# A change to a kernel

A Trainium2 kernel in raw Bass for eight cores. Each change is traced through the code before it is run; then its result is given, and at the end why.

## The inputs

From the reference program:

~~~python
D_MODEL = 1024
BATCH = 32
SEQ = 2048
DEPTH = 1
DEC_BATCH = 8
DEC_SEQ = 2048
PAST_LEN = 128
MLA_HEADS = 8
QK_NOPE = 128
QK_ROPE = 64
QK_HEAD = QK_NOPE + QK_ROPE
V_HEAD = 128
Q_LORA = 256
KV_LORA = 256
ROPE_THETA = 10000.0
Q_BLOCK = 128
CONV_DIM = 512
CONV_WIDTH = 31
D_FF = 4 * D_MODEL
EPS = 1e-6
IN_COLS = Q_LORA + KV_LORA + QK_ROPE + 2 * CONV_DIM + 2 * D_MODEL
SPLITS = [Q_LORA, Q_LORA + KV_LORA, Q_LORA + KV_LORA + QK_ROPE, Q_LORA + KV_LORA + QK_ROPE + 2 * CONV_DIM]
kernel_name = "gated_mla_conformer_encoder"
def setup_inputs(seed: int = 0) -> dict:
    key = jax.random.key(seed)
    ks = jax.random.split(key, 20)
    def w(k, shape, fan_in):
        return jax.random.normal(k, shape, jnp.float32) * (fan_in ** -0.5)
    def gain(k, shape):
        return 1.0 + 0.05 * jax.random.normal(k, shape, jnp.float32)
    def bias(k, shape):
        return 0.01 * jax.random.normal(k, shape, jnp.float32)
    L = DEPTH
    return {
        "x_prompt": jax.random.normal(ks[0], (BATCH, SEQ, D_MODEL), jnp.float32),
        "x_sample": jax.random.normal(ks[1], (DEC_BATCH, DEC_SEQ, D_MODEL), jnp.float32),
        "g_mix": gain(ks[2], (L, D_MODEL)),
        "w_in": w(ks[3], (L, D_MODEL, IN_COLS), D_MODEL),
        "g_q_lat": gain(ks[4], (L, Q_LORA)),
        "w_uq": w(ks[5], (L, Q_LORA, MLA_HEADS * QK_HEAD), Q_LORA),
        "g_kv_lat": gain(ks[6], (L, KV_LORA)),
        "w_ukv": w(ks[7], (L, KV_LORA, MLA_HEADS * (QK_NOPE + V_HEAD)), KV_LORA),
        "g_qk_q": gain(ks[8], (L, QK_HEAD)),
        "g_qk_k": gain(ks[9], (L, QK_HEAD)),
        "w_o_attn": w(ks[10], (L, MLA_HEADS * V_HEAD, D_MODEL), MLA_HEADS * V_HEAD),
        "w_dw": w(ks[11], (L, CONV_WIDTH, 1, CONV_DIM), CONV_WIDTH),
        "b_dw": bias(ks[12], (L, CONV_DIM)),
        "g_conv_ln": gain(ks[13], (L, CONV_DIM)),
        "b_conv_ln": bias(ks[14], (L, CONV_DIM)),
        "w_o_conv": w(ks[15], (L, CONV_DIM, D_MODEL), CONV_DIM),
        "w_out": w(ks[16], (L, D_MODEL, D_MODEL), D_MODEL),
        "g_ffn": gain(ks[17], (L, D_MODEL)),
        "w_ff1": w(ks[18], (L, D_MODEL, D_FF), D_MODEL),
        "w_ff2": w(ks[19], (L, D_FF, D_MODEL), D_FF),
    }
~~~

## The kernel

This version passes the check below. Parts that the changes do not touch are left out, as marked.

~~~python
import numpy as np
from contextlib import ExitStack
import concourse.bass as bass
import concourse.mybir as mybir
from concourse.bass_utils import run_bass_kernel_spmd
F32 = mybir.dt.float32
BF16 = mybir.dt.bfloat16
AF = mybir.ActivationFunctionType
ALU = mybir.AluOpType
D = 1024
H = 8
QKH = 192
QL = 256
KVL = 256
CD = 512
CW = 31
DFF = 4096
EPS = 1e-6
INC = 3648
QB = 512
NCORES = 8
RING = 3
RECIP_ACT = True
QUAD = None
def _dsize(dt):
    return mybir.dt.size(dt)
class Op:
    __slots__ = ("eng", "fn", "waits", "sig", "sigval", "dma_key", "dma_val")
class Sched:
    ENGS = ("pe", "act", "dve", "pool", "sp")
    def __init__(self, nc, es, tag):
        self.nc = nc
        self.es = es
        self.tag = tag
        self.streams = {e: [] for e in self.ENGS}
        self.recs = {}
        self.dma_cnt = {}
        self.nops = 0
# ... lines 39 to 57 left out
    def _scan(self, reg, is_write, deps, eng=None):
        name, lo, hi, p0, p1 = reg
        rr = name == "psum"
        for r in self.recs.get(name, ()):
            if r[0] < hi and lo < r[1] and r[2] < p1 and p0 < r[3]:
                if is_write or r[5] or (rr and r[4].eng != eng):
                    kind = "raw" if (r[5] and not is_write) else "other"
                    prev = deps.get(r[4])
                    if prev is None or kind == "raw":
                        deps[r[4]] = kind
    def _record(self, reg, op, is_write):
        name, lo, hi, p0, p1 = reg
        lst = self.recs.setdefault(name, [])
        if is_write:
            lst[:] = [r for r in lst if not (lo <= r[0] and r[1] <= hi and p0 <= r[2] and r[3] <= p1)]
        else:
            lst[:] = [r for r in lst if not (not r[5] and r[4].eng == op.eng and r[4].dma_key is None
                                             and op.dma_key is None
                                             and r[0] == lo and r[1] == hi and r[2] == p0 and r[3] == p1)]
        lst.append((lo, hi, p0, p1, op, is_write))
    def add(self, eng, fn, reads=(), writes=(), dma_key=None):
        op = Op()
        op.eng = eng
        op.fn = fn
        op.sig = False
        op.sigval = 0
        op.dma_key = dma_key
        op.dma_val = 0
        rregs = [g for g in (self.region(a) for a in reads) if g is not None]
        wregs = [g for g in (self.region(a) for a in writes) if g is not None]
        deps = {}
        for g in rregs:
            self._scan(g, False, deps, eng)
        for g in wregs:
            self._scan(g, True, deps, eng)
        waits = []
        for p, kind in deps.items():
            if p.dma_key is not None:
                waits.append(("dma", p.dma_key, 16 * self.dma_cnt[p.dma_key]))
            else:
                if p.eng == eng and eng == "pe":
                    continue
                p.sig = True
                waits.append(("eng", p))
        op.waits = waits
        for g in rregs:
            self._record(g, op, False)
        for g in wregs:
            self._record(g, op, True)
        if dma_key is not None:
            self.dma_cnt[dma_key] = self.dma_cnt.get(dma_key, 0) + 1
            op.dma_val = 16 * self.dma_cnt[dma_key]
        self.streams[eng].append(op)
        self.nops += 1
        return op
    def mm(self, out, lhsT, rhs, start, stop):
        self.add("pe", lambda e: e.matmul(out, lhsT=lhsT, rhs=rhs, start=start, stop=stop),
                 reads=[lhsT, rhs], writes=[out])
    def tr(self, out, in_, ident):
        self.add("pe", lambda e: e.transpose(out=out, in_=in_, identity=ident),
                 reads=[in_, ident], writes=[out])
    def act(self, out, in_, func, scale=1.0, bias=0.0, accum=None):
        reads = [in_]
        if not isinstance(scale, (int, float)):
            reads.append(scale)
        if not isinstance(bias, (int, float)):
            reads.append(bias)
        writes = [out] + ([accum] if accum is not None else [])
        kw = {}
        if accum is not None:
            kw["accum_out"] = accum
        self.add("act", lambda e: e.activation(out=out, in_=in_, func=func, scale=scale, bias=bias, **kw),
                 reads=reads, writes=writes)
    def rsqrt_act(self, out, in_, scale, eps):
        self.act(out, in_, AF.Ln, scale=scale, bias=eps)
        self.act(out, out, AF.Exp, scale=-0.5)
    def ts(self, eng, out, in0, s1, op0, s2=None, op1=None):
        reads = [in0]
        if not isinstance(s1, (int, float)):
            reads.append(s1)
        if s2 is not None and not isinstance(s2, (int, float)):
            reads.append(s2)
        kw = {}
        if op1 is not None:
            kw["op1"] = op1
        self.add(eng, lambda e: e.tensor_scalar(out=out, in0=in0, scalar1=s1, scalar2=s2, op0=op0, **kw),
                 reads=reads, writes=[out])
    def tt(self, eng, out, in0, in1, op):
        self.add(eng, lambda e: e.tensor_tensor(out=out, in0=in0, in1=in1, op=op),
                 reads=[in0, in1], writes=[out])
    def stt(self, out, in0, scalar, in1, op0, op1):
        reads = [in0, in1]
        if not isinstance(scalar, (int, float)):
            reads.append(scalar)
        self.add("dve", lambda e: e.scalar_tensor_tensor(out=out, in0=in0, scalar=scalar, in1=in1, op0=op0, op1=op1),
                 reads=reads, writes=[out])
    def copy(self, eng, out, in_):
        if eng == "act":
            self.add("act", lambda e: e.activation(out=out, in_=in_, func=AF.Copy), reads=[in_], writes=[out])
        else:
            self.add(eng, lambda e: e.tensor_copy(out=out, in_=in_), reads=[in_], writes=[out])
    def recip(self, out, in_, on_dve=False):
        if RECIP_ACT and not on_dve:
            self.act(out, in_, AF.Ln)
            self.act(out, out, AF.Exp, scale=-1.0)
        else:
            self.add("dve", lambda e: e.reciprocal(out=out, in_=in_), reads=[in_], writes=[out])
    def memset(self, eng, out, val):
        self.add(eng, lambda e: e.memset(out, val), writes=[out])
    def dma(self, out, in_, key, reads=(), writes=(), slow=False):
        kw = {"allow_slow_non_contiguous": True} if slow else {}
        self.add("sp", lambda e: e.dma_start(out=out, in_=in_, **kw), reads=reads, writes=writes, dma_key=key)
    def final_wait(self):
        op = Op()
        op.eng = "sp"
        op.fn = None
        op.sig = False
        op.sigval = 0
        op.dma_key = None
        op.dma_val = 0
        op.waits = [("dma", k, 16 * c) for k, c in self.dma_cnt.items()]
        self.streams["sp"].append(op)
    def emit(self):
        nc = self.nc
        es = self.es
        esem = {e: es.enter_context(nc.semaphore(f"{self.tag}_e_{e}")) for e in self.ENGS if e != "sp"}
        dsem = {}
        for i, k in enumerate(self.dma_cnt):
            dsem[k] = es.enter_context(nc.semaphore(f"{self.tag}_d{i}"))
        for e, ops in self.streams.items():
            n = 0
            for op in ops:
                if op.dma_key is None and op.sig:
                    n += 1
                    op.sigval = n
        def run(ename, eng):
            waited = {}
            for op in self.streams[ename]:
                for w in op.waits:
                    if w[0] == "dma":
                        sem, val, sid = dsem[w[1]], w[2], ("d", w[1])
                    else:
                        p = w[1]
                        sem, val, sid = esem[p.eng], p.sigval, ("e", p.eng)
                    if val > waited.get(sid, 0):
                        eng.wait_ge(sem, val)
                        waited[sid] = val
                if op.fn is None:
                    continue
                inst = op.fn(eng)
                if op.dma_key is not None:
                    inst.then_inc(dsem[op.dma_key], 16)
                elif op.sig:
                    inst.then_inc(esem[ename], 1)
        with nc.Block() as block:
            @block.tensor
            def _(e):
                run("pe", e)
            @block.scalar
            def _(e):
                run("act", e)
            @block.vector
            def _(e):
                run("dve", e)
            @block.gpsimd
            def _(e):
                run("pool", e)
            @block.sync
            def _(e):
                run("sp", e)
class BufPool:
    def __init__(self, items):
        self.free = list(items)
    def get(self):
        assert self.free, "buffer pool exhausted (emission-order bug)"
        return self.free.pop(0)
    def put(self, x):
        self.free.append(x)
    def take(self, x):
        for i, f in enumerate(self.free):
            if f is x:
                return self.free.pop(i)
        raise AssertionError("requested buffer not free (emission-order bug)")
class WStream:
    def __init__(self, sch, ring, units):
        self.sch = sch
        self.ring = ring
        self.units = units
        self.R = ring.shape[1]
        self.freeslots = list(range(self.R))
        self.next_load = 0
        self.next_get = 0
        self.loaded = {}
    def _pump(self):
        while self.freeslots and self.next_load < len(self.units):
            s = self.freeslots.pop(0)
            src = self.units[self.next_load]
            n = src.shape[1]
            self.sch.dma(out=self.ring[:, s, 0:n], in_=src, key=("w", s), writes=[self.ring[:, s, :]])
            self.loaded[self.next_load] = s
            self.next_load += 1
    def get(self):
        self._pump()
        i = self.next_get
        self.next_get += 1
        assert i in self.loaded, "weight ring too small for simultaneous units"
        s = self.loaded[i]
        return (i, self.ring[:, s, :])
    def done(self, h):
        s = self.loaded.pop(h[0])
        self.freeslots.append(s)
        self._pump()
def build_program(nseq, S, debug=(), stop=None):
    NT = S // 128
    NB = S // QB
    assert S % QB == 0
    nc = bass.Bass("TRN2", target_bir_lowering=False)
    def din(name, shape):
        return nc.dram_tensor(name, list(shape), F32, kind="ExternalInput").ap()
# ... lines 277 to 297 left out
    y_d = nc.dram_tensor("y", [nseq, S, D], F32, kind="ExternalOutput").ap()
    def scr(name, shape, dt=BF16):
        return nc.dram_tensor(name, list(shape), dt, kind="Internal").ap()
# ... lines 301 to 312 left out
    with ExitStack() as es:
        E = es.enter_context
        NSTG = 6
        stg = E(nc.sbuf_tensor("stg", [128, NSTG, 4096], F32))
        stb = E(nc.sbuf_tensor("stb", [128, NSTG, 4096], BF16))
        gc = E(nc.sbuf_tensor("gc", [128, 20], F32))
        tcs = E(nc.sbuf_tensor("tcs", [128, 2, NT, 64], F32))
        gro = E(nc.sbuf_tensor("gro", [128, 4, 64], F32))
        tqk = E(nc.sbuf_tensor("tqk", [128, 2, NT, 2, 64], F32))
        sch = Sched(nc, es, "p")
        sch.dma(out=gc[:, 0:8], in_=g_mix.rearrange("(k p) -> p k", p=128), key="gc", writes=[gc[:]], slow=True)
        sch.dma(out=gc[:, 8:16], in_=g_ffn.rearrange("(k p) -> p k", p=128), key="gc", writes=[gc[:]], slow=True)
        sch.dma(out=gc[:, 16:18], in_=g_q_lat.rearrange("(k p) -> p k", p=128), key="gc", writes=[gc[:]], slow=True)
        sch.dma(out=gc[:, 18:20], in_=g_kv_lat.rearrange("(k p) -> p k", p=128), key="gc", writes=[gc[:]], slow=True)
        sch.dma(out=tcs[:, 0, :, :], in_=cos_d.rearrange("(n p) d -> p n d", p=128), key="tc0", writes=[tcs[:, 0, :, :]])
        sch.dma(out=tcs[:, 1, :, :], in_=sin_d.rearrange("(n p) d -> p n d", p=128), key="tc1", writes=[tcs[:, 1, :, :]])
# ... lines 329 to 338 left out
        preps = []
        def prep(src, ncols, scale, stores, src_view=None):
            i = cnt[0] % NSTG
            cnt[0] += 1
            ceng = ("act", "dve", "act", "pool")[cnt[0] % 4]
            def do_load():
                dst = stg[:, i, 0:ncols] if src_view is None else src_view(stg[:, i, 0:ncols])
                sch.dma(out=dst, in_=src, key=("stg", i), writes=[stg[:, i, :]])
            def do_cast_store():
                if scale is not None:
                    sch.ts("dve", stb[:, i, 0:ncols], stg[:, i, 0:ncols], scale, ALU.mult)
                else:
                    sch.copy(ceng, stb[:, i, 0:ncols], stg[:, i, 0:ncols])
                for sv, dv in stores(stb[:, i, 0:ncols]):
                    sch.dma(out=dv, in_=sv, key=("stb", i), reads=[stb[:, i, :]])
# ... lines 354 to 358 left out
            def st_win(v, k=k):
                out = [(v[:, 0:256], sQ1[:, k * 256:(k + 1) * 256]),
                       (v[:, 256:576], sA1[:, k * 320:(k + 1) * 320])]
                for g in range(2):
                    for u in range(2):
                        out.append((v[:, 576 + g * 512 + u * 256:576 + g * 512 + (u + 1) * 256].rearrange("p (j n) -> p j n", j=2),
                                    sA2v[:, u, :, g, k, :]))
                for g in range(2):
                    out.append((v[:, 1600 + g * 1024:1600 + (g + 1) * 1024].rearrange("p (c n) -> p c n", n=128),
                                sMv[:, :, 12 + 8 * g + k, :]))
                return out
# ... lines 370 to 374 left out
            def st_ukv(v, k=k):
                v4 = v.rearrange("p (h g n) -> p h g n", h=8, g=2)
                d4 = sA3[:, k * 2048:(k + 1) * 2048].rearrange("p (g h n) -> p g h n", g=2, h=8)
                return [(v4[:, :, g, :], d4[:, g, :, :]) for g in range(2)]
# ... lines 379 to 396 left out
        ahead = NSTG - 1
        for idx in range(len(preps) + ahead):
            if idx < len(preps):
                preps[idx][0]()
            if idx >= ahead:
# ... lines 402 to 404 left out
    with ExitStack() as es:
        E = es.enter_context
        def sb(name, shape, dt):
            return E(nc.sbuf_tensor(name, list(shape), dt))
        KTn = sb("KTn", [128, 8, S], BF16)
        KTr = sb("KTr", [128, 2, S], BF16)
        Vt = sb("Vt", [128, NT, 1024], BF16)
        uT = sb("uT", [128, 4, S + 32], BF16)
        rk = sb("rk", [128, NT, 8], F32)
        wring = sb("wring", [128, RING, 4096], BF16)
        big = sb("big", [128, 16384], BF16)
        xT = sb("xT", [128, 8, QB], BF16)
        x1buf = sb("x1buf", [128, 4, 1024], F32)
        xn = sb("xn", [128, 2, 1024], BF16)
        latn = sb("latn", [128, 4, 256], BF16)
        latT = sb("latT", [128, 2, QB], BF16)
        tb = sb("tb", [128, 2048], BF16)
        qr = sb("qr", [128, 8, 64], BF16)
        krd = sb("krd", [128, 4, 128], BF16)
        tabs = sb("tabs", [128, 4, 2, 64], F32)
        gm = sb("gm", [128, 4, QB], F32)
        gsb = gm[:, 0:2, :]
        mtmp = gm[:, 2:4, :]
        cacc = gm
        psm = sb("psm", [128, 4, QB], BF16) if QUAD else None
        qlT_all = sb("qlT_all", [128, 2, S], BF16)
        latq = sb("latq", [128, 4, 256], BF16)
        rc = tb[:, 0:1024].bitcast(F32)
        lnT = sb("lnT", [128, 2, 512], BF16)
        junk = lnT[:, :, :].rearrange("p a n -> p (a n)")
        st = sb("st", [128, 256], F32)
        cst = sb("cst", [128, 64], F32)
        wdc = sb("wdc", [128, 4, CW], F32)
        ident = sb("ident", [128, 128], BF16)
        identf = sb("identf", [128, 128], F32)
        ones = sb("ones", [128, 128], BF16)
        psum = E(nc.psum_tensor("psum", [128, 8, 512], F32))
        hT = big[:, :].rearrange("p (k n) -> p k n", n=QB)
        QTn = big[:, 0:4096].rearrange("p (h n) -> p h n", n=QB)
        QTr = big[:, 4096:6144].rearrange("p (h n) -> p h n", n=QB)
        pring_v = big[:, 6144:10240].rearrange("p (h n) -> p h n", n=QB)
        attnT = big[:, 10240:14336].rearrange("p (h n) -> p h n", n=QB)
        uact = big[:, 14336:16384].rearrange("p (h n) -> p h n", n=QB)
        mT = QTn
        ss4 = st[:, 0:4]
        tmp4 = st[:, 4:8]
        rs4 = st[:, 8:12]
        ssQA = st[:, 216:224]
        tmpQA = st[:, 224:232]
        rsQA = st[:, 232:240]
        ssQ = ssQA[:, 0:4]
        ssA = ssQA[:, 4:8]
        rsQ = rsQA[:, 0:4]
        rsA = rsQA[:, 4:8]
        sskpe = st[:, 24:28]
        ssk = st[:, 32:64].rearrange("p (t h) -> p t h", h=8)
        zk = st[:, 64:96].rearrange("p (t h) -> p t h", h=8)
        ssq = st[:, 96:128].rearrange("p (t h) -> p t h", h=8)
        tmpq = st[:, 128:160].rearrange("p (t h) -> p t h", h=8)
        rq = st[:, 160:192].rearrange("p (t h) -> p t h", h=8)
        lsum = st[:, 192:196]
        lssq = st[:, 196:200]
        lmean = st[:, 200:204]
        lmsq = st[:, 204:208]
        lvar = st[:, 208:212]
        lrs = st[:, 212:216]
        mhalf = cst[:, 0:32]
        gqn = cst[:, 32:33]
        gkn = cst[:, 33:34]
        gln = cst[:, 36:40]
        bln = cst[:, 40:44]
        bdw = cst[:, 44:48]
        sch = Sched(nc, es, "m")
        pbank = [psum[:, i, :] for i in range(8)]
        ps = BufPool(pbank)
        pring = BufPool([pring_v[:, i, :] for i in range(8)])
        units = []
        for s in range(nseq):
            for b in range(NB):
                units += [sQ1, sA1, sA2[0], sA2[1], sA3]
            for b in range(NB):
                units += [sQ2] + [sM[c] for c in range(8)] + [sO[0], sO[1]]
                units += [sF1[u] for u in range(8)] + [sF2[u] for u in range(8)]
        W = WStream(sch, wring, units)
        def dbg(name, ap, dt=None):
            if name not in debug or name in dbg_out:
                return
            dt = dt or ap.dtype
            t = nc.dram_tensor("dbg_" + name, list(ap.shape), dt, kind="ExternalOutput").ap()
            dbg_out[name] = t
            sch.dma(out=t, in_=ap, key="dbg", reads=[ap])
        sch.memset("pool", ident[:], 0.0)
        sch.add("pool", lambda e: e.affine_select(out=ident[:], in_=ident[:], compare_op=ALU.not_equal, fill=1.0,
                                                  base=0, pattern=[[-1, 128]], channel_multiplier=1),
                reads=[ident[:]], writes=[ident[:]])
        sch.memset("pool", identf[:], 0.0)
        sch.add("pool", lambda e: e.affine_select(out=identf[:], in_=identf[:], compare_op=ALU.not_equal, fill=1.0,
                                                  base=0, pattern=[[-1, 128]], channel_multiplier=1),
                reads=[identf[:]], writes=[identf[:]])
        sch.memset("pool", ones[:], 1.0)
        sch.memset("pool", cst[:, 0:32], -0.5)
        sch.memset("pool", uT[:], 0.0)
        sch.memset("pool", KTr[:], 0.0)
        sch.dma(out=cst[:, 32:33], in_=g_qk_q[0:128].rearrange("(p o) -> p o", o=1), key="cst", writes=[cst[:, 32:64]], slow=True)
        sch.dma(out=cst[:, 33:34], in_=g_qk_k[0:128].rearrange("(p o) -> p o", o=1), key="cst", writes=[cst[:, 32:64]], slow=True)
        sch.dma(out=cst[:, 36:40], in_=g_conv_ln.rearrange("(i p) -> p i", p=128), key="cst", writes=[cst[:, 32:64]], slow=True)
        sch.dma(out=cst[:, 40:44], in_=b_conv_ln.rearrange("(i p) -> p i", p=128), key="cst", writes=[cst[:, 32:64]], slow=True)
        sch.dma(out=cst[:, 44:48], in_=b_dw.rearrange("(i p) -> p i", p=128), key="cst", writes=[cst[:, 32:64]], slow=True)
        wdr = mtmp[0:CW, 0, :]
        sch.dma(out=wdr, in_=w_dw, key="wdr", writes=[wdr])
        bk = ps.get()
        for i in range(4):
            sch.tr(bk[:, i * CW:(i + 1) * CW], mtmp[0:CW, 0, i * 128:(i + 1) * 128], identf[0:CW, 0:CW])
        sch.copy("dve", wdc[:], bk[:, 0:4 * CW].rearrange("p (i j) -> p i j", i=4))
        ps.put(bk)
        def load_x(s, b):
            for t in range(4):
                r0 = b * QB + t * 128
                sch.dma(out=x1buf[:, t, :], in_=x_d[s, r0:r0 + 128, :], key=("x", t), writes=[x1buf[:, t, :]])
        def norm_stats():
            for t in range(4):
                sch.act(junk[:, :], x1buf[:, t, :], AF.Square, accum=ss4[:, t:t + 1])
            sch.rsqrt_act(rs4, ss4, 1.0 / D, EPS)
        def norm_stats_tile(t):
            sch.act(junk[:, :], x1buf[:, t, :], AF.Square, accum=ss4[:, t:t + 1])
            sch.rsqrt_act(rs4[:, t:t + 1], ss4[:, t:t + 1], 1.0 / D, EPS)
        def norm_tile(t):
            i = t % 2
            sch.ts("dve", xn[:, i, :], x1buf[:, t, :], rs4[:, t:t + 1], ALU.mult)
            bT = ps.get()
            bTb = bT.bitcast(BF16)
            for k in range(8):
                sch.tr(bTb[:, k * 128:(k + 1) * 128], xn[:, i, k * 128:(k + 1) * 128], ident[:])
            sch.copy("act" if t % 2 else "dve", xT[:, :, t * 128:(t + 1) * 128],
                     bTb.rearrange("p (k n) -> p k n", n=128))
            ps.put(bT)
        def norm_T():
            norm_stats()
            for t in range(4):
                norm_tile(t)
        def phaseA(s, b):
            tok0 = b * QB
            sch.dma(out=tabs[:], in_=sTK[:, b * 4:(b + 1) * 4, :, :], key="tab", writes=[tabs[:]])
            has_next = b + 1 < NB
# ... lines 549 to 557 left out
            for t in range(4):
                bk = ps.get()
                banks.append(bk)
                xs = xT[:, :, t * 128:(t + 1) * 128]
                for k in range(8):
                    sch.mm(bk[:, 0:256], xs[:, k, :], wQ1[1][:, k * 256:(k + 1) * 256], k == 0, k == 7)
                for k in range(8):
                    sch.mm(bk[:, 256:512], xs[:, k, :], wA1[1][:, k * 320:k * 320 + 256], k == 0, k == 7)
                for k in range(8):
                    sch.mm(bky[:, t * 64:(t + 1) * 64], xs[:, k, :], wA1[1][:, k * 320 + 256:(k + 1) * 320], k == 0, k == 7)
                sch.act(junk[:, 0:256], bk[:, 0:256], AF.Square, accum=ssQ[:, t:t + 1])
                sch.act(junk[:, 256:512], bk[:, 256:512], AF.Square, accum=ssA[:, t:t + 1])
                sch.act(junk[:, 512:576], bky[:, t * 64:(t + 1) * 64], AF.Square, accum=sskpe[:, t:t + 1])
            W.done(wQ1)
            W.done(wA1)
            sch.rsqrt_act(rsQA, ssQA, 1.0 / KVL, EPS)
            t1 = mtmp[:, 0, 0:256].rearrange("p (t d) -> p t d", d=64)
            t2 = mtmp[:, 0, 256:512].rearrange("p (t d) -> p t d", d=64)
            ky4 = bky[:, 0:256].rearrange("p (t d) -> p t d", d=64)
            sch.tt("dve", t1, ky4, tabs[:, :, 0, :], ALU.mult)
            sch.tt("dve", t2[:, :, 0:32], ky4[:, :, 32:64], tabs[:, :, 1, 0:32], ALU.mult)
            sch.tt("dve", t2[:, :, 32:64], ky4[:, :, 0:32], tabs[:, :, 1, 32:64], ALU.mult)
            ps.put(bky)
            krd4 = krd[:, :, :].rearrange("p t (r d) -> p t r d", r=2)
            sch.tt("dve", krd4[:, :, 0, :], t1, t2, ALU.add)
            sch.tt("dve", krd4[:, :, 1, :], t1, t2, ALU.add)
            for t in range(4):
                bk = banks[t]
                sch.ts("dve", latn[:, t, :], bk[:, 256:512], rsA[:, t:t + 1], ALU.mult)
                sch.ts("dve", latq[:, t, :], bk[:, 0:256], rsQ[:, t:t + 1], ALU.mult)
                ps.put(bk)
            def conv_pair(wA2, j, i):
                ba = ps.get()
                bg = ps.get()
                for k in range(8):
                    o = ((j * 2 + 1) * 8 + k) * 128
                    sch.mm(bg[:, :], wA2[1][:, o:o + 128], xT[:, k, :], k == 0, k == 7)
                for k in range(8):
                    o = ((j * 2 + 0) * 8 + k) * 128
                    sch.mm(ba[:, :], wA2[1][:, o:o + 128], xT[:, k, :], k == 0, k == 7)
                sch.act(gsb[:, j, :], bg[:, :], AF.Sigmoid)
                sch.tt("dve", uT[:, i, 16 + tok0:16 + tok0 + QB], ba[:, :], gsb[:, j, :], ALU.mult)
                ps.put(ba)
                ps.put(bg)
            def lat_T(t):
                bT = ps.get()
                bTb = bT.bitcast(BF16)
                sch.tr(bTb[:, 0:128], latn[:, t, 0:128], ident[:])
                sch.tr(bTb[:, 128:256], latn[:, t, 128:256], ident[:])
                sch.tr(bTb[:, 256:384], krd[:, t, :], ident[:])
                sch.tr(bTb[:, 384:512], latq[:, t, 0:128], ident[:])
                sch.tr(bTb[:, 512:640], latq[:, t, 128:256], ident[:])
                sch.copy("act", latT[:, :, t * 128:(t + 1) * 128], bTb[:, 0:256].rearrange("p (c n) -> p c n", n=128))
                sch.copy("act", KTr[0:64, 0, tok0 + t * 128:tok0 + (t + 1) * 128], bTb[0:64, 256:384])
                sch.copy("act", KTr[64:128, 1, tok0 + t * 128:tok0 + (t + 1) * 128], bTb[64:128, 256:384])
                sch.copy("dve", qlT_all[:, :, tok0 + t * 128:tok0 + (t + 1) * 128],
                         bTb[:, 384:640].rearrange("p (c n) -> p c n", n=128))
                ps.put(bT)
            wA2a = W.get()
# ... lines 617 to 625 left out
            def kv_front(t):
                tile = b * 4 + t
                bks = [ps.get(), ps.get()]
                bvs = [ps.get(), ps.get()]
                for hf in range(2):
                    for c in range(2):
                        sch.mm(bks[hf][:, :], latT[:, c, t * 128:(t + 1) * 128],
                               wA3[1][:, c * 2048 + hf * 512:c * 2048 + (hf + 1) * 512], c == 0, c == 1)
                for hf in range(2):
                    for c in range(2):
                        sch.mm(bvs[hf][:, :], latT[:, c, t * 128:(t + 1) * 128],
# ... lines 637 to 641 left out
                for hf in range(2):
                    sch.copy("dve", tb[:, o + hf * 512:o + (hf + 1) * 512], bks[hf][:, :])
                    sch.copy("act", Vt[:, tile, hf * 512:(hf + 1) * 512], bvs[hf][:, :])
                for x in bks + bvs:
                    ps.put(x)
            def kv_back(t):
                o = (t % 2) * 1024
                bT = ps.get()
                bTb = bT.bitcast(BF16)
                for h in range(8):
                    sch.tr(bTb[:, h * 128:(h + 1) * 128], tb[:, o + h * 128:o + (h + 1) * 128], ident[:])
                sch.ts("dve", KTn[:, :, tok0 + t * 128:tok0 + (t + 1) * 128],
                       bTb.rearrange("p (h n) -> p h n", n=128), gkn, ALU.mult)
                ps.put(bT)
            conv_pair(wA2b, 0, 2)
# ... lines 657 to 670 left out
                norm_tile(3)
                if b + 2 < NB:
                    load_x(s, b + 2)
            kv_front(3)
            kv_back(2)
            kv_back(3)
            W.done(wA3)
            for t in range(4):
                sch.ts("dve", zk[:, t, :], ssk[:, t, :], sskpe[:, t:t + 1], ALU.add, QKH * EPS, ALU.add)
            sch.rsqrt_act(rk[:, b * 4:(b + 1) * 4, :], zk, 1.0, 0.0)
        def phaseBC(s, b):
            tok0 = b * QB
            sch.dma(out=tabs[:], in_=sTQ[:, b * 4:(b + 1) * 4, :, :], key="tab", writes=[tabs[:]])
            wQ2 = W.get()
            tb3 = tb[:, 0:1536].rearrange("p (h d) -> p h d", d=QKH)
            xnf = xn[:, :, :].rearrange("p a n -> p (a n)").bitcast(F32)
            t1 = xnf[:, 0:512].rearrange("p (h d) -> p h d", d=64)
            t2 = xnf[:, 512:1024].rearrange("p (h d) -> p h d", d=64)
            qb = {}
            qsets = [(0, 1, 2), (3, 4, 5)]
            conv_ops = [(j, i) for j in range(CW) for i in range(4)]
            conv_pos = [0]
            def conv_emit(nmax):
                while nmax > 0 and conv_pos[0] < len(conv_ops):
                    j, i = conv_ops[conv_pos[0]]
                    conv_pos[0] += 1
                    nmax -= 1
                    src = uT[:, i, tok0 + j + 1:tok0 + j + 1 + QB]
                    if j == 0:
                        sch.ts("dve", cacc[:, i, :], src, wdc[:, i, 0:1], ALU.mult, bdw[:, i:i + 1], ALU.add)
                    else:
                        sch.stt(cacc[:, i, :], src, wdc[:, i, j:j + 1], cacc[:, i, :], ALU.mult, ALU.add)
            def q_stage1(t):
                idx = qsets[t % 2]
                bq = [ps.take(pbank[i]) for i in idx]
                qv = psum[:, idx[0]:idx[0] + 3, :].rearrange("p b n -> p (b n)")
                qb[t] = (bq, qv)
                for j in range(3):
                    for c in range(2):
                        sch.mm(bq[j][:, :], qlT_all[:, c, tok0 + t * 128:tok0 + (t + 1) * 128],
                               wQ2[1][:, c * 1536 + j * 512:c * 1536 + (j + 1) * 512], c == 0, c == 1)
                for h in range(8):
                    jo = (h % 5) * QKH
                    sch.act(junk[:, jo:jo + QKH], qv[:, h * QKH:(h + 1) * QKH], AF.Square, accum=ssq[:, t, h:h + 1])
                sch.rsqrt_act(rq[:, t, :], ssq[:, t, :], 1.0 / QKH, EPS)
            def q_stage2(t):
                bq, qv = qb.pop(t)
                for h in range(8):
                    if h % 2 == 0:
                        sch.ts("dve", tb[:, h * QKH:(h + 1) * QKH], qv[:, h * QKH:(h + 1) * QKH], rq[:, t, h:h + 1], ALU.mult)
                    else:
                        sch.act(tb[:, h * QKH:(h + 1) * QKH], qv[:, h * QKH:(h + 1) * QKH], AF.Copy, scale=rq[:, t, h:h + 1])
                for x in bq:
                    ps.put(x)
                cosb = tabs[:, t, 0:1, :].broadcast_to([128, 8, 64])
                sch.tt("dve", t1, tb3[:, :, 128:192], cosb, ALU.mult)
                sch.tt("dve", t2[:, :, 0:32], tb3[:, :, 160:192], tabs[:, t, 1:2, 0:32].broadcast_to([128, 8, 32]), ALU.mult)
                sch.tt("dve", t2[:, :, 32:64], tb3[:, :, 128:160], tabs[:, t, 1:2, 32:64].broadcast_to([128, 8, 32]), ALU.mult)
                sch.tt("dve", qr[:, :, :], t1, t2, ALU.add)
                bT = ps.take(pbank[6])
                bTb = bT.bitcast(BF16)
                for h in range(8):
                    sch.tr(bTb[:, h * 128:(h + 1) * 128], tb3[:, h, 0:128], ident[:])
                bT2 = ps.take(pbank[7])
                bT2b = bT2.bitcast(BF16)
                qr2 = qr[:, :, :].rearrange("p h d -> p (h d)")
                for p in range(4):
                    sch.tr(bT2b[:, p * 128:(p + 1) * 128], qr2[:, p * 128:(p + 1) * 128], ident[:])
                conv_emit(4)
                sch.ts("dve", QTn[:, :, t * 128:(t + 1) * 128], bTb.rearrange("p (h n) -> p h n", n=128), gqn, ALU.mult)
                ps.put(bT)
                sch.copy("act", QTr[:, :, t * 128:(t + 1) * 128], bT2b[:, 0:512].rearrange("p (h n) -> p h n", n=128))
                ps.put(bT2)
            q_stage1(0)
# ... lines 745 to 752 left out
            LA = 4
            acc = {}
            pslots = {}
            def qk(i):
                h, kt = steps[i]
                bs = ps.get()
                sch.mm(bs[:, :], KTn[:, h, kt * 128:(kt + 1) * 128], QTn[:, h, :], True, False)
                sch.mm(bs[:, :], KTr[:, h % 2, kt * 128:(kt + 1) * 128], QTr[:, h // 2, :], False, True)
                p = pring.get()
                pslots[i] = p
                sch.act(p, bs[:, :], AF.Exp, scale=rk[:, kt, h:h + 1])
                ps.put(bs)
            quad = {}
            qcnt = [0]
            def pv(i):
                h, kt = steps[i]
                if kt == 0:
                    acc[h] = (ps.get(), ps.get())
                ao, asum = acc[h]
                p = pslots.pop(i)
                sch.mm(ao[:, :], Vt[:, kt, h * 128:(h + 1) * 128], p, kt == 0, kt == NT - 1)
                if QUAD:
                    quad.setdefault(h, []).append(p)
                    if kt % 4 == 3:
# ... lines 777 to 779 left out
                        qcnt[0] += 1
                        sch.tt(QUAD, sa, p0, p1, ALU.add)
                        sch.tt(QUAD, sb_, p2, p3, ALU.add)
                        sch.tt(QUAD, sa, sa, sb_, ALU.add)
                        sch.mm(asum[:, :], ones[:], sa, kt == 3, kt == NT - 1)
                        for x in (p0, p1, p2, p3):
                            pring.put(x)
                else:
                    sch.mm(asum[:, :], ones[:], p, kt == 0, kt == NT - 1)
                    pring.put(p)
                if kt % 4 == 3:
                    conv_emit(5)
                if kt == NT - 1:
                    sch.recip(rc, asum[:, :], on_dve=(h >= H - 2))
                    sch.tt("dve", attnT[:, h, :], ao[:, :], rc, ALU.mult)
                    ps.put(ao)
                    ps.put(asum)
                    del acc[h]
            def ln_part1(t):
                i2 = t % 2
                bk = ps.get()
                for i in range(4):
                    sch.tr(bk[:, i * 128:(i + 1) * 128], cacc[:, i, t * 128:(t + 1) * 128], identf[:])
                sch.act(lnT[:, i2, :], bk[:, :], AF.Identity, accum=lsum[:, t:t + 1])
                sch.act(lnT[:, i2, :], bk[:, :], AF.Square, accum=lssq[:, t:t + 1])
                c = slice(t, t + 1)
                sch.ts("dve", lmean[:, c], lsum[:, c], 1.0 / CD, ALU.mult)
                sch.tt("dve", lmsq[:, c], lmean[:, c], lmean[:, c], ALU.mult)
                sch.ts("dve", lvar[:, c], lssq[:, c], 1.0 / CD, ALU.mult, EPS, ALU.add)
                sch.tt("dve", lvar[:, c], lvar[:, c], lmsq[:, c], ALU.subtract)
                sch.rsqrt_act(lrs[:, c], lvar[:, c], 1.0, 0.0)
                sch.ts("dve", lnT[:, i2, :], bk[:, :], lmean[:, c], ALU.subtract, lrs[:, c], ALU.mult)
                ps.put(bk)
            def ln_part2(t):
                i2 = t % 2
                bT = ps.get()
                bTb = bT.bitcast(BF16)
                for i in range(4):
                    sch.tr(bTb[:, i * 128:(i + 1) * 128], lnT[:, i2, i * 128:(i + 1) * 128], ident[:])
                for i in range(4):
                    sch.act(uact[:, i, t * 128:(t + 1) * 128], bTb[:, i * 128:(i + 1) * 128], AF.Silu,
                            scale=gln[:, i:i + 1], bias=bln[:, i:i + 1])
                ps.put(bT)
            ln_at = {}
            for t in range(4):
                p1 = (H - 2) * NT + LA + 1 + t * (NT // 2)
                ln_at.setdefault(p1, []).append((1, t))
                ln_at.setdefault(p1 + 7, []).append((2, t))
            ln_done = set()
            def ln_run(part, t):
                if (part, t) in ln_done:
                    return
                ln_done.add((part, t))
                if part == 1:
                    if t == 0:
                        conv_emit(10 ** 6)
                    ln_part1(t)
                else:
                    ln_part2(t)
            n = len(steps)
            for i in range(n + LA):
                if i < n:
# ... lines 842 to 857 left out
            dbg("cacc", cacc[:])
            dbg("uact", uact)
            for c in range(8):
                wM = W.get()
                bga, bgc, bao, bco = ps.get(), ps.get(), ps.get(), ps.get()
                for k in range(8):
                    sch.mm(bga[:, :], wM[1][:, (12 + k) * 128:(13 + k) * 128], xT[:, k, :], k == 0, k == 7)
                for k in range(8):
                    sch.mm(bgc[:, :], wM[1][:, (20 + k) * 128:(21 + k) * 128], xT[:, k, :], k == 0, k == 7)
                for k in range(8):
                    sch.mm(bao[:, :], wM[1][:, k * 128:(k + 1) * 128], attnT[:, k, :], k == 0, k == 7)
                for k in range(4):
                    sch.mm(bco[:, :], wM[1][:, (8 + k) * 128:(9 + k) * 128], uact[:, k, :], k == 0, k == 3)
                W.done(wM)
                sch.act(gsb[:, 0, :], bga[:, :], AF.Sigmoid)
                sch.act(gsb[:, 1, :], bgc[:, :], AF.Sigmoid)
                sch.tt("dve", mtmp[:, 0, :], bao[:, :], gsb[:, 0, :], ALU.mult)
                sch.tt("dve", mtmp[:, 1, :], bco[:, :], gsb[:, 1, :], ALU.mult)
                sch.tt("pool", mT[:, c, :], mtmp[:, 0, :], mtmp[:, 1, :], ALU.add)
                for x in (bga, bgc, bao, bco):
                    ps.put(x)
            dbg("mT", mT)
            wO = [W.get(), W.get()]
            for t in range(4):
                for hf in range(2):
                    bk = ps.get()
                    for k in range(8):
                        sch.mm(bk[:, :], mT[:, k, t * 128:(t + 1) * 128], wO[hf][1][:, k * 512:(k + 1) * 512], k == 0, k == 7)
                    sch.tt("dve", x1buf[:, t, hf * 512:(hf + 1) * 512], bk[:, :], x1buf[:, t, hf * 512:(hf + 1) * 512], ALU.add)
                    ps.put(bk)
                norm_stats_tile(t)
                if t >= 2:
                    norm_tile(t - 2)
            norm_tile(2)
            norm_tile(3)
            W.done(wO[0])
            W.done(wO[1])
            dbg("x1", x1buf[:])
            for u in range(8):
                wF = W.get()
                for m in range(4):
                    bk = ps.get()
                    for k in range(8):
                        sch.mm(bk[:, :], wF[1][:, k * 512 + m * 128:k * 512 + (m + 1) * 128], xT[:, k, :], k == 0, k == 7)
                    j = m % 2
                    sch.act(mtmp[:, j, :], bk[:, :], AF.Relu)
                    ps.put(bk)
                    sch.tt("pool", hT[:, u * 4 + m, :], mtmp[:, j, :], mtmp[:, j, :], ALU.mult)
                W.done(wF)
            yb = [ps.get() for _ in range(8)]
            for u in range(8):
                wF = W.get()
                for kk in range(4):
                    k = u * 4 + kk
                    for t in range(4):
                        for hf in range(2):
                            sch.mm(yb[t * 2 + hf][:, :], hT[:, k, t * 128:(t + 1) * 128],
                                   wF[1][:, kk * 1024 + hf * 512:kk * 1024 + (hf + 1) * 512], k == 0, k == 31)
                W.done(wF)
            for t in range(4):
                for hf in range(2):
                    sch.tt("dve", x1buf[:, t, hf * 512:(hf + 1) * 512], yb[t * 2 + hf][:, :],
                           x1buf[:, t, hf * 512:(hf + 1) * 512], ALU.add)
                    ps.put(yb[t * 2 + hf])
                r0 = tok0 + t * 128
                sch.dma(out=y_d[s, r0:r0 + 128, :], in_=x1buf[:, t, :], key=("y", t), reads=[x1buf[:, t, :]])
# ... lines 924 to 946 left out
def rope_tables(S):
    inv_freq = (1.0 / (np.float32(10000.0) ** (np.arange(0, 64, 2, dtype=np.float32) / np.float32(64)))).astype(np.float32)
    pos = np.arange(S, dtype=np.float32)
    ang = pos[:, None] * inv_freq[None, :]
    ang = np.concatenate([ang, ang], axis=-1).astype(np.float32)
    cos = np.cos(ang).astype(np.float32)
    sin = np.sin(ang).astype(np.float32)
    sin_s = sin.copy()
    sin_s[:, 0:32] = -sin_s[:, 0:32]
    return cos, sin_s
WNAMES = ["g_mix", "w_in", "g_q_lat", "w_uq", "g_kv_lat", "w_ukv", "g_qk_q", "g_qk_k", "w_o_attn", "w_dw", "b_dw",
          "g_conv_ln", "b_conv_ln", "w_o_conv", "w_out", "g_ffn", "w_ff1", "w_ff2"]
def weight_map(inputs):
    m = {}
    for n in WNAMES:
        a = np.asarray(inputs[n], dtype=np.float32)
        a = a[0]
        if n == "w_dw":
            a = a.reshape(CW, CD)
        m[n] = np.ascontiguousarray(a)
    return m
_PROG = {}
def kernel(**inputs):
    xp = np.asarray(inputs["x_prompt"], dtype=np.float32)
    xs = np.asarray(inputs["x_sample"], dtype=np.float32)
    S = xp.shape[1]
# ... lines 973 to 993 left out
~~~

## The check

Each version is built for the chip and then run in the instruction-level simulator with its race detector on. The run must end, and the outputs must be finite and agree with the reference within bounds. A version can fail by a data race, a semaphore race, a deadlock, NaN or inf, wrong values, a read of memory that it has not written, or a refusal by the build. The simulator fills memory that was never written with NaN and refuses most reads of bytes that still belong to an earlier tile.

## Change 1, to the kernel above

~~~diff
--- before.py
+++ after.py
@@ -20,7 +20,6 @@
 QB = 512
 NCORES = 8
 RING = 3
-RECIP_ACT = True
 QUAD = None
 def _dsize(dt):
     return mybir.dt.size(dt)
@@ -128,9 +127,13 @@
             kw["accum_out"] = accum
         self.add("act", lambda e: e.activation(out=out, in_=in_, func=func, scale=scale, bias=bias, **kw),
                  reads=reads, writes=writes)
-    def rsqrt_act(self, out, in_, scale, eps):
-        self.act(out, in_, AF.Ln, scale=scale, bias=eps)
-        self.act(out, out, AF.Exp, scale=-0.5)
+    def rsqrt(self, out, in_, scale, eps):
+        self.ts("dve", out, in_, scale, ALU.mult, eps, ALU.add)
+        sh = out.shape
+        mh = self.mhalf[:, 0:int(np.prod(sh[1:]))]
+        if len(sh) == 3:
+            mh = mh.rearrange("p (a b) -> p a b", b=sh[2])
+        self.tt("pool", out, out, mh, ALU.pow)
     def ts(self, eng, out, in0, s1, op0, s2=None, op1=None):
         reads = [in0]
         if not isinstance(s1, (int, float)):
@@ -156,12 +159,8 @@
             self.add("act", lambda e: e.activation(out=out, in_=in_, func=AF.Copy), reads=[in_], writes=[out])
         else:
             self.add(eng, lambda e: e.tensor_copy(out=out, in_=in_), reads=[in_], writes=[out])
-    def recip(self, out, in_, on_dve=False):
-        if RECIP_ACT and not on_dve:
-            self.act(out, in_, AF.Ln)
-            self.act(out, out, AF.Exp, scale=-1.0)
-        else:
-            self.add("dve", lambda e: e.reciprocal(out=out, in_=in_), reads=[in_], writes=[out])
+    def recip(self, out, in_):
+        self.add("dve", lambda e: e.reciprocal(out=out, in_=in_), reads=[in_], writes=[out])
     def memset(self, eng, out, val):
         self.add(eng, lambda e: e.memset(out, val), writes=[out])
     def dma(self, out, in_, key, reads=(), writes=(), slow=False):
@@ -431,6 +430,7 @@
         latq = sb("latq", [128, 4, 256], BF16)
         rc = tb[:, 0:1024].bitcast(F32)
         lnT = sb("lnT", [128, 2, 512], BF16)
+        lnh = xn[:, :, :].rearrange("p a n -> p (a n)").bitcast(F32).rearrange("p (a i n) -> p a i n", a=2, n=128)
         junk = lnT[:, :, :].rearrange("p a n -> p (a n)")
         st = sb("st", [128, 256], F32)
         cst = sb("cst", [128, 64], F32)
@@ -471,10 +471,11 @@
         mhalf = cst[:, 0:32]
         gqn = cst[:, 32:33]
         gkn = cst[:, 33:34]
-        gln = cst[:, 36:40]
-        bln = cst[:, 40:44]
+        gln = cst[:, 48:52]
+        bln = cst[:, 52:56]
         bdw = cst[:, 44:48]
         sch = Sched(nc, es, "m")
+        sch.mhalf = mhalf
         pbank = [psum[:, i, :] for i in range(8)]
         ps = BufPool(pbank)
         pring = BufPool([pring_v[:, i, :] for i in range(8)])
@@ -515,7 +516,8 @@
         bk = ps.get()
         for i in range(4):
             sch.tr(bk[:, i * CW:(i + 1) * CW], mtmp[0:CW, 0, i * 128:(i + 1) * 128], identf[0:CW, 0:CW])
-        sch.copy("dve", wdc[:], bk[:, 0:4 * CW].rearrange("p (i j) -> p i j", i=4))
+        sch.ts("dve", wdc[:], bk[:, 0:4 * CW].rearrange("p (i j) -> p i j", i=4), 0.5, ALU.mult)
+        sch.ts("dve", cst[:, 48:56], cst[:, 36:44], 0.5, ALU.mult)
         ps.put(bk)
         def load_x(s, b):
             for t in range(4):
@@ -524,10 +526,10 @@
         def norm_stats():
             for t in range(4):
                 sch.act(junk[:, :], x1buf[:, t, :], AF.Square, accum=ss4[:, t:t + 1])
-            sch.rsqrt_act(rs4, ss4, 1.0 / D, EPS)
+            sch.rsqrt(rs4, ss4, 1.0 / D, EPS)
         def norm_stats_tile(t):
             sch.act(junk[:, :], x1buf[:, t, :], AF.Square, accum=ss4[:, t:t + 1])
-            sch.rsqrt_act(rs4[:, t:t + 1], ss4[:, t:t + 1], 1.0 / D, EPS)
+            sch.rsqrt(rs4[:, t:t + 1], ss4[:, t:t + 1], 1.0 / D, EPS)
         def norm_tile(t):
             i = t % 2
             sch.ts("dve", xn[:, i, :], x1buf[:, t, :], rs4[:, t:t + 1], ALU.mult)
@@ -570,7 +572,7 @@
                 sch.act(junk[:, 512:576], bky[:, t * 64:(t + 1) * 64], AF.Square, accum=sskpe[:, t:t + 1])
             W.done(wQ1)
             W.done(wA1)
-            sch.rsqrt_act(rsQA, ssQA, 1.0 / KVL, EPS)
+            sch.rsqrt(rsQA, ssQA, 1.0 / KVL, EPS)
             t1 = mtmp[:, 0, 0:256].rearrange("p (t d) -> p t d", d=64)
             t2 = mtmp[:, 0, 256:512].rearrange("p (t d) -> p t d", d=64)
             ky4 = bky[:, 0:256].rearrange("p (t d) -> p t d", d=64)
@@ -595,8 +597,8 @@
                 for k in range(8):
                     o = ((j * 2 + 0) * 8 + k) * 128
                     sch.mm(ba[:, :], wA2[1][:, o:o + 128], xT[:, k, :], k == 0, k == 7)
-                sch.act(gsb[:, j, :], bg[:, :], AF.Sigmoid)
-                sch.tt("dve", uT[:, i, 16 + tok0:16 + tok0 + QB], ba[:, :], gsb[:, j, :], ALU.mult)
+                sch.act(gsb[:, j, :], bg[:, :], AF.Tanh, scale=0.5)
+                sch.stt(uT[:, i, 16 + tok0:16 + tok0 + QB], gsb[:, j, :], 1.0, ba[:, :], ALU.add, ALU.mult)
                 ps.put(ba)
                 ps.put(bg)
             def lat_T(t):
@@ -677,7 +679,7 @@
             W.done(wA3)
             for t in range(4):
                 sch.ts("dve", zk[:, t, :], ssk[:, t, :], sskpe[:, t:t + 1], ALU.add, QKH * EPS, ALU.add)
-            sch.rsqrt_act(rk[:, b * 4:(b + 1) * 4, :], zk, 1.0, 0.0)
+            sch.rsqrt(rk[:, b * 4:(b + 1) * 4, :], zk, 1.0, 0.0)
         def phaseBC(s, b):
             tok0 = b * QB
             sch.dma(out=tabs[:], in_=sTQ[:, b * 4:(b + 1) * 4, :, :], key="tab", writes=[tabs[:]])
@@ -712,7 +714,7 @@
                 for h in range(8):
                     jo = (h % 5) * QKH
                     sch.act(junk[:, jo:jo + QKH], qv[:, h * QKH:(h + 1) * QKH], AF.Square, accum=ssq[:, t, h:h + 1])
-                sch.rsqrt_act(rq[:, t, :], ssq[:, t, :], 1.0 / QKH, EPS)
+                sch.rsqrt(rq[:, t, :], ssq[:, t, :], 1.0 / QKH, EPS)
             def q_stage2(t):
                 bq, qv = qb.pop(t)
                 for h in range(8):
@@ -790,7 +792,7 @@
                 if kt % 4 == 3:
                     conv_emit(5)
                 if kt == NT - 1:
-                    sch.recip(rc, asum[:, :], on_dve=(h >= H - 2))
+                    sch.recip(rc, asum[:, :])
                     sch.tt("dve", attnT[:, h, :], ao[:, :], rc, ALU.mult)
                     ps.put(ao)
                     ps.put(asum)
@@ -807,7 +809,7 @@
                 sch.tt("dve", lmsq[:, c], lmean[:, c], lmean[:, c], ALU.mult)
                 sch.ts("dve", lvar[:, c], lssq[:, c], 1.0 / CD, ALU.mult, EPS, ALU.add)
                 sch.tt("dve", lvar[:, c], lvar[:, c], lmsq[:, c], ALU.subtract)
-                sch.rsqrt_act(lrs[:, c], lvar[:, c], 1.0, 0.0)
+                sch.rsqrt(lrs[:, c], lvar[:, c], 1.0, 0.0)
                 sch.ts("dve", lnT[:, i2, :], bk[:, :], lmean[:, c], ALU.subtract, lrs[:, c], ALU.mult)
                 ps.put(bk)
             def ln_part2(t):
@@ -816,9 +818,13 @@
                 bTb = bT.bitcast(BF16)
                 for i in range(4):
                     sch.tr(bTb[:, i * 128:(i + 1) * 128], lnT[:, i2, i * 128:(i + 1) * 128], ident[:])
+                hf3 = lnh[:, 0, :, :]
+                tf3 = lnh[:, 1, :, :]
                 for i in range(4):
-                    sch.act(uact[:, i, t * 128:(t + 1) * 128], bTb[:, i * 128:(i + 1) * 128], AF.Silu,
-                            scale=gln[:, i:i + 1], bias=bln[:, i:i + 1])
+                    sch.ts("dve", hf3[:, i, :], bTb[:, i * 128:(i + 1) * 128], gln[:, i:i + 1], ALU.mult,
+                           bln[:, i:i + 1], ALU.add)
+                sch.act(tf3, hf3, AF.Tanh)
+                sch.stt(uact[:, :, t * 128:(t + 1) * 128], tf3, 1.0, hf3, ALU.add, ALU.mult)
                 ps.put(bT)
             ln_at = {}
             for t in range(4):
@@ -869,10 +875,10 @@
                 for k in range(4):
                     sch.mm(bco[:, :], wM[1][:, (8 + k) * 128:(9 + k) * 128], uact[:, k, :], k == 0, k == 3)
                 W.done(wM)
-                sch.act(gsb[:, 0, :], bga[:, :], AF.Sigmoid)
-                sch.act(gsb[:, 1, :], bgc[:, :], AF.Sigmoid)
-                sch.tt("dve", mtmp[:, 0, :], bao[:, :], gsb[:, 0, :], ALU.mult)
-                sch.tt("dve", mtmp[:, 1, :], bco[:, :], gsb[:, 1, :], ALU.mult)
+                sch.act(gsb[:, 0, :], bga[:, :], AF.Tanh, scale=0.5)
+                sch.act(gsb[:, 1, :], bgc[:, :], AF.Tanh, scale=0.5)
+                sch.stt(mtmp[:, 0, :], gsb[:, 0, :], 1.0, bao[:, :], ALU.add, ALU.mult)
+                sch.stt(mtmp[:, 1, :], gsb[:, 1, :], 1.0, bco[:, :], ALU.add, ALU.mult)
                 sch.tt("pool", mT[:, c, :], mtmp[:, 0, :], mtmp[:, 1, :], ALU.add)
                 for x in (bga, bgc, bao, bco):
                     ps.put(x)
@@ -883,7 +889,8 @@
                     bk = ps.get()
                     for k in range(8):
                         sch.mm(bk[:, :], mT[:, k, t * 128:(t + 1) * 128], wO[hf][1][:, k * 512:(k + 1) * 512], k == 0, k == 7)
-                    sch.tt("dve", x1buf[:, t, hf * 512:(hf + 1) * 512], bk[:, :], x1buf[:, t, hf * 512:(hf + 1) * 512], ALU.add)
+                    sch.stt(x1buf[:, t, hf * 512:(hf + 1) * 512], bk[:, :], 0.5, x1buf[:, t, hf * 512:(hf + 1) * 512],
+                            ALU.mult, ALU.add)
                     ps.put(bk)
                 norm_stats_tile(t)
                 if t >= 2:
~~~

### Trace

1. Hunks in order.
 - `RECIP_ACT` is removed.
 - `rsqrt_act` (ACT Ln, Exp) becomes `rsqrt`: DVE `tensor_scalar`, then Pool `tensor_tensor` with `ALU.pow` against `mhalf`.
 - `recip` becomes DVE only.
 - `lnh` is a new fp32 view over `xn`.
 - `gln`/`bln` move to `cst[:, 48:52]`/`cst[:, 52:56]`, and `sch.mhalf` is set.
 - `wdc` is scaled by 0.5, and a new DVE op fills `cst[:, 48:56]`.
 - `norm_stats`, `norm_stats_tile`, `rsQA`, `rk`, `rq` and `lrs` call `rsqrt`.
 - `conv_pair` uses Tanh plus `stt`.
 - `ln_part2` replaces Silu by DVE affine, ACT Tanh, DVE `stt`.
 - The two gates in the `wM` loop use Tanh plus `stt`.
 - The `wO` residual uses `stt` with 0.5.

2. Shapes in `rsqrt`. `norm_stats` gives [128,4], so `mh` is `mhalf[:, 0:4]`. `rs4[:, t:t+1]` gives width 1, `rsQA` gives 8, `rq[:, t, :]` is [128,8], and `lrs[:, c]` is 1. `rk[:, b*4:(b+1)*4, :]` is [128,4,8]: the product is 32, exactly the width of `mhalf = cst[:, 0:32]`, and the rearrange with b=8 gives [128,4,8]. Every shape matches.

3. Who writes `mhalf` before the first pow? `sch.memset("pool", cst[:, 0:32], -0.5)` stands ahead of every phase. The five `cst` DMAs declare `cst[:, 32:64]`, which is disjoint. The pow reads `mh` through `add`, so it gets a dependency on that memset. `p.eng == eng and eng == "pe"` skips only PE, so the Pool-to-Pool wait is emitted. `sch.mhalf = mhalf` is set just after `Sched(nc, es, "m")`, and the class has no slots. None of the printed calls on the "p" scheduler uses `rsqrt`.

4. Is the pow legal on its engine? All its operands are slices of `st`, `rk` or `cst`: SBUF, fp32. None is in PSUM, which GpSimd cannot reach (the Trainium skill, PSUM page). Whether the builder takes `ALU.pow` on Pool is not shown by any line or stated in the skill; it stays a small residue.

5. Ordering around the pow. For `rs4[:, 0:1]`: ACT Square writes `ss4` through `accum` (declared), DVE `ts` reads it and waits on ACT, Pool reads and rewrites `out` and waits on DVE. Then `norm_tile` on DVE reads `rs4[:, t:t+1]` and finds the Pool write as its newest covering record. A later rewrite of `rs4` by DVE is WAR against the readers and WAW against Pool; `_scan` takes both. For `rq`, the odd-h ACT readers use `scale=rq[...]`, which `act` adds to reads. The removed ACT pair takes only its own waits with it, since waits are derived afresh per op.

6. Values. `ts` computes in*scale+eps and pow -0.5 gives the same number as exp(-0.5*ln(scale*in+eps)). For `zk`, scale 1.0 and eps 0.0 leave positive values. For `lvar`, EPS is already added. `float` 0.0 is passed on as `scalar2=s2`, so op1 has its scalar.

7. Startup constants. The `ts` reading `cst[:, 36:44]` overlaps the five DMA writes with key "cst". Each of those overlaps the previous one's declared region, so they are serial, and the DVE wait is 16*5 = 80: all landed. Columns 36:40 go to 48:52 (gain), 40:44 to 52:56 (bias), and 56 is below the 64 columns. `bdw` at 44:48 is untouched. The write to 48:56 is WAW against the DMA record that spans 32:64, covered by the same wait. Later DVE reads of `gln[:, i:i+1]` find this op and wait on DVE.

8. Depthwise weights. `wdc` is written from `bk[:, 0:124]` viewed as (4,31), times 0.5. The transposes fill 4*31 columns, so no unwritten PSUM is read. `conv_pair` now stores (1+tanh(g/2))*a = 2*sigmoid(g)*a into `uT`. In `conv_emit` every tap j=0..30 uses `wdc`, so 0.5*2 = 1, and `bdw` is added once unscaled. The pad columns of `uT` are zero under any factor. The conv result is unchanged.

9. `conv_pair` operands: in0 `gsb` in SBUF, in1 `ba` in PSUM. One PSUM tensor, within the skill's limit of one for a VectorE instruction. `stt` lists both as reads, and `bg` and `ba` go back to the pool only after that emission. A later PE write waits on the ACT and DVE readers.

10. Does `lnh` fit? `xn` is 2*1024 bf16 = 4096 bytes = 1024 fp32; (a=2, i, n=128) gives i=4. `lnh[:, 0]` is elements 0..511, `lnh[:, 1]` is 512..1023.

11. Can `lnh` destroy live data? `xn` holds either a `norm_tile` result, consumed by transposes in the same call, or `t1`/`t2` in `q_stage2`, consumed by the `qr` add there. For t=0, part 1 is due at i = 6*NT+5 and part 2 at +7, inside attention, whose `qk` needs complete `QTn`. The call is atomic in emission, so no `xn` value straddles it. Access conflicts with PE readers of `xn` or DVE readers of `t1` are found under the name `xn`. `region` is left out, but `xnf` is the same kind of bitcast view in passing code; nothing is inferred beyond that.

12. Inside `ln_part2`: four DVE writes to `hf3[:, i, :]` from `bTb`, with the PE transposes as RAW; ACT reads all of `hf3`; DVE `stt` reads `tf3` (wait on ACT) and `hf3`. At t=1 the DVE write of `hf3` meets the earlier ACT and DVE readers as WAR, and ACT's `tf3` meets the DVE reader. With h=z/2, (tanh(h)+1)*h = z*sigmoid(z). `uact[:, :, t*128:(t+1)*128]` is [128,4,128], matching both inputs. It is fully written after t=3.

13. Gates. c=0, 3 and 7 alike: `mtmp` holds 2*sigmoid*product, so `mT` is doubled in bf16, an exact power of two. The Pool add reads SBUF `mtmp` only. `stt(bk, 0.5, x1buf)` gives 0.5*psum + x, written over the same access pattern elementwise, as the old add did. FFN and y have no stray factor.

14. `recip`: DVE reads `asum` in PSUM and writes `rc` in SBUF fp32, then `tt` reads `rc`; both the RAW and the next head's WAW on `tb` carry DVE waits. This form already ran for heads 6 and 7. Are any old callers left? All printed uses of `rsqrt_act`, `on_dve` and `RECIP_ACT` are replaced.

15. Deadlock? Every wait points backward in one emission order, and each engine's stream keeps that order, so no cycle forms. PSUM get/put pairs keep their counts: no bank is held longer at emission. SBUF does not grow.

16. Weighing: the factors of two cancel, and every new access is declared. The riskiest new access is `lnh` over `xn`; `_scan` over the common buffer, with atomic use in `norm_tile` and `q_stage2`, closes it. The remaining doubt is `ALU.pow` on Pool and the unseen `region`. The forecast is a pass.

Verdict before the run: it passes the check (chance of passing: 91 in 100).

### Result

The version passed the check. It also gave the right result on a Trainium2 chip.

## Why change 1 passed

A near version was refused by the build:

~~~text
AssertionError: tensor_scalar on nc.gpsimd: op0=pow and op1=bypass must each be one of bypass, add, subtract, mult, max, min, is_equal, is_gt, is_ge, is_le, is_lt, the Pool engine's TENSOR_SCALAR op set (neuron-cc: NCC_IXCG966 "Instruction engine check failed (Pool)"; a bit-vector op pair is a Vector-engine-only form there, NCC_IBIR766). not_equal and the bit-vector ops run on nc.vector.tensor_scalar; divide, pow, mod and abs_max on neither engine's tensor_scalar
  line 220, in emit: @block.gpsimd
  line 222, in _: run("pool", e)
  line 205, in run: inst = op.fn(eng)
  line 145, in <lambda>: self.add(eng, lambda e: e.tensor_scalar(out=out, in0=in0, scalar1=s1, scalar2=s2, op0=op0, **kw),
~~~

From that version to this one:

~~~diff
--- before.py
+++ after.py
@@ -129,9 +129,10 @@
                  reads=reads, writes=writes)
     def rsqrt(self, out, in_, scale, eps):
-        if scale != 1.0 and eps:
-            self.ts("dve", out, in_, scale, ALU.mult, eps, ALU.add)
-            self.ts("pool", out, out, -0.5, ALU.pow)
-        else:
-            self.ts("pool", out, in_, eps, ALU.add, -0.5, ALU.pow)
+        self.ts("dve", out, in_, scale, ALU.mult, eps, ALU.add)
+        sh = out.shape
+        mh = self.mhalf[:, 0:int(np.prod(sh[1:]))]
+        if len(sh) == 3:
+            mh = mh.rearrange("p (a b) -> p a b", b=sh[2])
+        self.tt("pool", out, out, mh, ALU.pow)
     def ts(self, eng, out, in0, s1, op0, s2=None, op1=None):
         reads = [in0]
@@ -475,4 +476,5 @@
         bdw = cst[:, 44:48]
         sch = Sched(nc, es, "m")
+        sch.mhalf = mhalf
         pbank = [psum[:, i, :] for i in range(8)]
         ps = BufPool(pbank)
~~~

The riskiest place is the power in `rsqrt`, moved from ACT's Ln and Exp to Pool. It holds because the exponent arrives as a tensor: `self.tt("pool", out, out, mh, ALU.pow)`. The builder accepted this form, the check passed, and the chip gave the right result.

The near version wrote `self.ts("pool", out, out, -0.5, ALU.pow)`. With no second operation given, that is the message's `op0=pow and op1=bypass`. The message states the rule: the Pool `tensor_scalar` set lacks pow, and neither engine's `tensor_scalar` takes it. Its other branch, `ALU.add, -0.5, ALU.pow`, breaks the same rule, but no printed message names it. The rule comes from the message.

The tensor form needs an exponent that is already written, here one of matching shape. `sch.memset("pool", cst[:, 0:32], -0.5)` fills 32 columns. The widest use, `rk[:, b * 4:(b + 1) * 4, :]`, needs 4*8 = 32, and the rearrange gives it that shape. `sch.mhalf = mhalf` makes the name available. All these operands are in SBUF, which Pool needs since it cannot reach PSUM. The multiply and add run on DVE as `ALU.mult` and `ALU.add` in every case, and declared reads and writes give the waits on both sides of the Pool operation.

The trace in hindsight. Steps 2 to 5 decided the core: the shapes up to 32 columns, the earlier memset, SBUF operands and the waits on both sides. Step 4 left the real risk open, "Whether the builder takes `ALU.pow` on Pool"; the build and the chip run settle that for `tensor_tensor`, and the near version shows it is refused for `tensor_scalar`. Step 16 ranked `lnh` over `xn` as riskiest, and kept the power as a remaining doubt. Step 11 partly rests on left-out lines: `region`, and the loop that calls `ln_run`. The pass is consistent with its reading of both.

To carry over. When a change moves a power to Pool, check the operation against the set of the exact instruction form: pow is refused in `tensor_scalar` with a constant exponent, while `tensor_tensor` with a filled SBUF exponent of equal shape passed here.
